# A change to a kernel

A Trainium2 kernel in raw Bass. Each change is traced through the code before it is run; then its result is given, and at the end why.

## The inputs

From the reference program:

~~~python
D_MODEL = 1024
BATCH = 1
SEQ = 256
DEPTH = 1
RWKV_WIDTH = D_MODEL // 2
RWKV_HEAD = 64
RWKV_HEADS = RWKV_WIDTH // RWKV_HEAD
DECAY_RANK = 64
AAA_RANK = 64
GATE_RANK = 128
RWKV_SPLITS = (RWKV_WIDTH, 2 * RWKV_WIDTH, 3 * RWKV_WIDTH,
               3 * RWKV_WIDTH + DECAY_RANK, 3 * RWKV_WIDTH + DECAY_RANK + AAA_RANK)
N_RWKV_COLS = 3 * RWKV_WIDTH + DECAY_RANK + AAA_RANK + GATE_RANK
LNX_EPS = 64e-5
S5_WIDTH = D_MODEL // 2
S5_GROUP = 16
S5_GROUPS = S5_WIDTH // S5_GROUP
S5_STATE = 64
STEP_MIN = 1e-3
STEP_MAX = 1e-1
N_IN_COLS = N_RWKV_COLS + S5_WIDTH + 2 * D_MODEL
D_FF = 256 * ((8 * D_MODEL // 3 + 255) // 256)
CONV_WIDTH = 3
NORM_EPS = 1e-6
DEPTH_2 = 2
CTX_LEN = 256
GRID_W = 64
GLA_HEADS = 4
GLA_KEY = D_MODEL // 2
GLA_VAL = D_MODEL
GLA_DK = GLA_KEY // GLA_HEADS
GLA_DV = GLA_VAL // GLA_HEADS
GLA_GATE_RANK = 16
GLA_TAU = 16.0
GLA_CHUNK = 64
MLA_HEADS = D_MODEL // 128
MLA_Q_RANK = 3 * D_MODEL // 8
MLA_KV_RANK = D_MODEL // 4
MLA_NOPE = 128
def setup_inputs(seed=0):
    out = dict(first_inputs(seed))
    for name, value in second_inputs(seed + 1).items():
        if name != "x":
            out[name + "_2"] = value
    return out
def setup_inputs(seed=0):
    import zlib
    import numpy as np
    out = dict(_drawn_inputs(seed))
    spreads = {}
    factors = {'b_gate': 8.0,
     'rwkv_w2': 8.0,
     'rwkv_lnx_b': 4.528,
     's5_a_re': 8.0,
     's5_b_glu': 8.0,
     'ffn_conv_b': 3.477,
     'ctx_2': 8.0,
     'c_ctx_2': 8.0,
     'b_ada_2': 6.305,
     'b_in_2': 8.0,
     'gla_wa_f_2': 8.0,
     'gla_ba_f_2': 44.443,
     'gla_wa_b_2': 8.0,
     'gla_ba_b_2': 33.67,
     'gla_norm_g_2': 8.0,
     'mla_q_norm_2': 8.0,
     'mla_kv_norm_2': 8.0,
     'mla_wuq_2': 8.0,
     'mla_wukv_2': 6.327,
     'mla_wo_2': 6.447,
     'conv_dw_2': 2.856,
     'conv_db_2': 8.0,
     'conv_ln_g_2': 35.404,
     'conv_ln_b_2': 64.0,
     'ffn_db_2': 8.0}
    for name, (base, spread) in spreads.items():
        noise = np.random.default_rng([zlib.crc32(name.encode()), seed]).standard_normal(out[name].shape)
        drawn = base * np.exp(spread * noise) if base else spread * noise
        out[name] = __import__('jax').numpy.asarray(drawn.astype(out[name].dtype))
    for name, factor in factors.items():
        out[name] = (out[name] * factor).astype(out[name].dtype)
    return out
~~~

## The kernel

This version passes the check below. Parts that the changes do not touch are left out, as marked.

~~~python
from contextlib import ExitStack
import numpy as np
import concourse.bass as bass
from concourse import mybir
P = 128
F32 = mybir.dt.float32
U32 = mybir.dt.uint32
ALU = mybir.AluOpType
ACT = mybir.ActivationFunctionType
AX_X = mybir.AxisListType.X
D = 1024
DT = D // P
TX = 256
# ... lines 14 to 25 left out
FT = FF1 // P
LAYERS = 2
# ... lines 28 to 34 left out
IN0 = dict(q=0, k=512, v=1024, r=2048, f=3072, b=3088, cq=3104, ckv=3488, kr=3744, ca=3808, cg=4832, gate=5856)
# ... lines 36 to 45 left out
RING = 6
WARM = 12
SLAB = 8
# ... lines 49 to 51 left out
def swapped(n):
    out = []
    for c in range(64):
        axis, half, f = c // 32, (c // 16) % 2, c % 16
# ... lines 56 to 67 left out
def shape_tables():
# ... lines 69 to 99 left out
    part = np.zeros((P, P))
    part[[64 * e + s for e in range(2) for s in swapped(64)], np.arange(P)] = 1
    return one, np.concatenate(mats + masks + [rope, twice.astype(np.float32), part.astype(np.float32)], 1)
ONE_NAMES = ["ident", "blk64", "low16 up16", "lowoff id64", "up64 upd64", "strips"]
# ... lines 104 to 149 left out
class Ffn:
    def __init__(self, tag, l, up, down, n, src, ready, z, zz, u, turns, down_turns, wsum, part):
        self.tag, self.l, self.up, self.down, self.hn, self.src, self.ready = tag, l, up, down, n // 2, src, ready
        self.z, self.zz, self.u, self.turns, self.down_turns, self.wsum, self.part = z, zz, u, turns, down_turns, wsum, part
    def key(self, m):
        return (self.tag, "up", m)
    def down_key(self, q):
        return (self.tag, "dn", q // len(DOWN), q % len(DOWN))
    def cols(self, c):
# ... lines 159 to 170 left out
        self.hn, self.wsum, self.part, self.seq = hn, wsum, part, seq
    def before(self, key, back=1):
# ... lines 173 to 176 left out
        self.sem, self.table, self.n = sem, table, 0
    def step(self, name=None):
        self.n += 1
        if name is not None:
            self.table[name] = (self.sem, self.n)
        return 1
def build(nc, t_in, out, known):
    table, stream, slab_last, job_of, slab_at = {}, [], {}, {}, {}
    ctx = ExitStack()
    with ctx:
        total = 53200
        sb = ctx.enter_context(nc.sbuf_tensor("sb", [P, total], F32))
        ps = ctx.enter_context(nc.psum_tensor("ps", [P, BANKS, 512], F32))
        sem = lambda n: ctx.enter_context(nc.semaphore(n))
        vector_steps, scalar_steps, pool_steps = sem("vector_steps"), sem("scalar_steps"), sem("pool_steps")
        tensor_jobs = sem("tensor_jobs")
        slab_loaded = [sem(f"slab_loaded{i}") for i in range(RING)]
        loaded = {n: sem("loaded_" + n) for n in ("x0", "x1", "par", "one", "rows1", "s5", "two0", "two1", "rowsl0", "rowsl1", "cond", "ctx")}
# ... lines 195 to 213 left out
        C = {n: one[:, i, :] for i, n in enumerate(ONE_NAMES)}
# ... lines 215 to 217 left out
        mod = alloc(LAYERS, 48, 2)
        X = alloc(DT, 512)
        eps_col = alloc(4)
        q_bias = alloc(LAYERS, 4)
        coef = alloc(LAYERS * 2, 2 * DT, 2)
        cond = alloc(DT, CONDW)
        base_top = top[0]
        def pc(key, i=0, n=1):
# ... lines 226 to 229 left out
        T, A, V, G = (Steps(x, table) for x in "TAVG")
        def step_of(step):
            if not known:
                return tensor_jobs, 1
            return names[known[step][0]], known[step][1]
        def at(step):
            return step_of(step)[1]
# ... lines 237 to 305 left out
        ffn1 = Ffn("f1", 0, "ffn_w_up", "ffn_w_down", TX, h, ("V", ("n3", "n", DT - 1)),
# ... lines 307 to 310 left out
        H = alloc(DT, 512)
# ... lines 312 to 328 left out
        S = alloc(2, GH, GDV)
# ... lines 330 to 339 left out
        Y = sb[:, b2_mark + 4864:b2_mark + 8960].rearrange("p (a b) -> p a b", b=512)
# ... lines 341 to 367 left out
        lnS = alloc(512)
        lnq = alloc(2, 512)
        gtc = alloc(DT, 512)
# ... lines 371 to 412 left out
        def open_job(key, hold=False):
            while jobs[0] % BANKS in held:
                jobs[0] += 1
            b = jobs[0] % BANKS
            jobs[0] += 1
            if hold:
                held.add(b)
            if b in bank_job:
                pe.wait_ge(*step_of(("free", bank_job[b])))
            bank_job[b] = key
            job_of[key] = b
            return ps[:, b, :]
        open_slabs = []
        def close_job(key):
            for s in open_slabs:
                slab_last[s] = ("job", key)
            open_slabs.clear()
            return T.step(("job", key))
# ... lines 431 to 435 left out
        def tile(name, l, r0, c):
            i = len(stream)
            stream.append((name, l, r0, c))
            s = i // SLAB
            if i % SLAB == 0:
                pe.wait_ge(slab_loaded[s % RING], 16 * (s // RING + 1))
            if i % SLAB == SLAB - 1:
                open_slabs.append(s)
            return ring[:, s % RING, i % SLAB, :]
        def tile4(name, l, r0, c):
# ... lines 446 to 450 left out
            first = tile(name, l, r0, c)
# ... lines 452 to 475 left out
        def v_block_sums(key, buf, free):
# ... lines 477 to 481 left out
            half = lambda s, q: ring[:, s % RING, 4 * q:4 * q + 4, :]
# ... lines 483 to 494 left out
            part_product(b, a11, src(0, 0), True).then_inc(tensor_jobs, T.step(("job", (key, "P1"))))
# ... lines 496 to 501 left out
            part_product(c, sums[0], turn(0), True).then_inc(tensor_jobs, T.step(("job", (key, "P5"))))
            pe.wait_ge(vector_steps, at(("S2", key)))
            pe.wait_ge(scalar_steps, at(("P1", key)))
            part_product(b, sums[1], turn(1), False).then_inc(tensor_jobs, T.step(("job", (key, "P6"))))
            a = open_job((key, "a"))[:, 0:hn]
            part_product(a, a12, src(1, 0), True).then_inc(tensor_jobs, T.step(("job", (key, "a"))))
            pe.wait_ge(vector_steps, at(("S3", key)))
            pe.wait_ge(scalar_steps, at(("P6", key)))
            part_product(b, a21, turn(2), False).then_inc(tensor_jobs, T.step(("job", (key, "P7"))))
            pe.wait_ge(vector_steps, at(("S4", key)))
            pe.wait_ge(scalar_steps, at(("P5", key)))
            part_product(c, sums[2], src(1, 1), False).then_inc(tensor_jobs, T.step(("job", (key, "c"))))
# ... lines 514 to 531 left out
            act.wait_ge(tensor_jobs, at(("job", (key, name))))
# ... lines 533 to 537 left out
            act.wait_ge(tensor_jobs, at(("job", (key, "b"))))
# ... lines 539 to 546 left out
            ve.wait_ge(tensor_jobs, at(("job", (key, "a"))))
# ... lines 548 to 551 left out
            ve.wait_ge(tensor_jobs, at(("job", (key, "c"))))
# ... lines 553 to 562 left out
        def t_pair(g, key, s, name, l, c1, c2, ready=None, first=False, product=part_product):
# ... lines 564 to 570 left out
            product(b, a11, src(0, 0), True).then_inc(tensor_jobs, T.step(("job", (key, "P1"))))
# ... lines 572 to 577 left out
            product(c, sums[0], turn(0), True).then_inc(tensor_jobs, T.step(("job", (key, "P5"))))
            pe.wait_ge(vector_steps, at(("S2", key)))
            pe.wait_ge(scalar_steps, at(("P1", key)))
            product(b, sums[1], turn(1), False).then_inc(tensor_jobs, T.step(("job", (key, "P6"))))
            a = open_job((key, "a"))[:, 0:hn]
            product(a, a12, src(1, 0), True).then_inc(tensor_jobs, T.step(("job", (key, "a"))))
            pe.wait_ge(vector_steps, at(("S3", key)))
            pe.wait_ge(scalar_steps, at(("P6", key)))
            product(b, a21, turn(2), False).then_inc(tensor_jobs, T.step(("job", (key, "P7"))))
            pe.wait_ge(vector_steps, at(("S4", key)))
            pe.wait_ge(scalar_steps, at(("P5", key)))
            product(c, sums[2], src(1, 1), False).then_inc(tensor_jobs, T.step(("job", (key, "c"))))
# ... lines 590 to 606 left out
        def a_pair_part(g, key, i, scale=1.0, bias=None):
            name, bk, read = UP_PARTS[i]
            old = g.before(key)
            act.wait_ge(tensor_jobs, at(("job", (key, name))))
# ... lines 611 to 619 left out
        def v_pair_parts(g, key, dst, scale=1.0, view=lambda x: x, then=None):
# ... lines 621 to 626 left out
                    ve.wait_ge(tensor_jobs, at(("job", (key, job))))
# ... lines 628 to 661 left out
                        ins.then_inc(tensor_jobs, T.step(("job", (f.tag, "dn", p, bk))))
# ... lines 663 to 677 left out
        def v_down_parts(f, p, dst, store=None, first_done=None):
            if p == 0:
                down_sums(f, 1)
            for q in (3 * p + 2, 3 * p + 3):
                if q < 12:
                    down_sums(f, q)
            got = {n_: ((f.tag, "dn", p, bk), x) for n_, bk, x in DOWN_BANKS}
            def ps_of(n_):
                key, x = got[n_]
                ve.wait_ge(tensor_jobs, at(("job", key)))
                return bank(key)[:, x * f.hn:(x + 1) * f.hn]
            def done(bk):
                table[("free", (f.tag, "dn", p, bk))] = ("V", V.n)
            def add(to, a, b):
                ve.wait_ge(vector_steps, V.n)
                ve.tensor_tensor(to, a, b, ALU.add).then_inc(vector_steps, V.step())
            def block(m, c, a, b, bk):
                add(dst(2 * p + m, c), a, b)
                table[(f.tag, "C", 2 * p + m, c)] = ("V", V.n)
                done(bk)
                if store is not None:
                    store(2 * p + m, c)
            p1, u = f.part[:, 0, :], f.part[:, 1, :]
            src = ps_of("P1")
            ve.wait_ge(vector_steps, V.n)
            ve.tensor_copy(p1, src).then_inc(vector_steps, V.step())
            block(0, 0, p1, ps_of("P2"), "A")
            add(u, p1, ps_of("P6"))
            add(p1, u, ps_of("P5"))
            block(0, 1, p1, ps_of("P3"), "C")
            if first_done is not None:
                first_done()
            add(u, u, ps_of("P7"))
            done("D")
            block(1, 1, u, ps_of("P5"), "B")
            block(1, 0, u, ps_of("P4"), "E")
            if p < 3:
                down_sums(f, 3 * p + 4)
        def project(key, name, l, ms, kt, rhs, n, ready=None):
            o = open_job(key)
            for i, c in enumerate(ms):
                for k in range(kt):
                    if ready is not None and i == 0:
                        pe.wait_ge(*step_of(ready(k)))
                    w = tile(name, l, k * P, c)
# ... lines 723 to 728 stand in the diff
                pe.wait_ge(*step_of(ready(k)))
                for j, (key, ms) in enumerate(jobs_):
                    for i, c in enumerate(ms):
                        w = tile(name, l, k * P, c)
                        ins = pe.matmul(o[j][:, i * n:(i + 1) * n], w, rhs(k), start=(k == 0 and i == 0), stop=(k == kt - 1), skip_group_check=True)
                        slab_done(ins, k == kt - 1)
                    if k == kt - 1:
                        ins.then_inc(tensor_jobs, T.step(("job", key)) if j < len(jobs_) - 1 else close_job(key))
        def bank(key):
            return ps[:, job_of[key], :]
        def ones_sum(key, src, kt, n, stat="ones"):
# ... lines 740 to 743 left out
        def a_norm(tag, src, ready=None):
            for k in range(DT):
                if ready is not None:
                    act.wait_ge(*step_of(ready(k)))
                act.activation(tmp8[:, k, :], src[:, k, :], ACT.Square).then_inc(scalar_steps, A.step((tag, "sq", k)))
            a_rstd(tag)
        def both_tables():
            act.add_instruction(mybir.InstLoadActFuncSet(name=nc.get_next_instruction_name(), engine=mybir.EngineType.Activation, act_func_set_id=LN_EXP_SET))
        def a_rstd(tag):
            both_tables()
            act.wait_ge(tensor_jobs, at(("job", (tag, "ms"))))
# ... lines 755 to 767 left out
        def v_norm(tag, src, dst, gain, resid=None):
# ... lines 769 to 778 left out
            ve.tensor_tensor(resid[:, k, :], resid[:, k, :], dst[:, k, :], ALU.add).then_inc(vector_steps, V.step((tag, "res", k)))
        def t_proj1(which, js):
            for j in js:
                c = (NRW if which == "u" else 0) + 2 * j * P
                project((which, j), "w_in", 0, [c, c + P], DT, lambda k: h[:, k, :], TX,
                        ready=(lambda k: ("n1", "n", k)) if (which, j) == ("u", 0) else None)
# ... lines 785 to 790 left out
                act.wait_ge(tensor_jobs, at(("job", (which, j))))
                act.copy(dst, bank((which, j)).rearrange("p (a b) -> p a b", b=TX)).then_inc(scalar_steps, A.step(("free", (which, j))))
        def a_gate1(j):
            act.wait_ge(tensor_jobs, at(("job", ("g", j))))
# ... lines 795 to 811 left out
                    act.wait_ge(tensor_jobs, at(("job", (n, j))))
# ... lines 813 to 816 left out
                act.wait_ge(tensor_jobs, at(("job", ("zg", j))))
# ... lines 818 to 829 left out
            act.wait_ge(tensor_jobs, at(("job", ("ss", 1))))
# ... lines 831 to 881 left out
                ve.wait_ge(tensor_jobs, at(("job", ("ss", j))))
# ... lines 883 to 911 left out
                ve.wait_ge(tensor_jobs, at(("job", ("bo", j))))
# ... lines 913 to 932 left out
                    act.wait_ge(tensor_jobs, at(("job", ("tr", n, tt))))
# ... lines 934 to 937 left out
        CHAIN = [("N2", "NdT", "Nd", "A"), ("N2T", "Nd", "NdT", "A"), ("Y", "N2", "Y", "V+"), ("N4", "N2T", "N2", "A"),
# ... lines 939 to 960 left out
                    ve.wait_ge(tensor_jobs, at(("job", ("gr", n, e))))
# ... lines 962 to 992 left out
        def a_chain(s, e):
            res, lh, rh, who = CHAIN[s]
            act.wait_ge(tensor_jobs, at(("job", ("ch", s, e))))
            act.copy(flat(mats(e, res)), bank(("ch", s, e))).then_inc(scalar_steps, A.step(("free", ("ch", s, e))))
            table[("m", s, e)] = table[("free", ("ch", s, e))]
        def v_chain(s, e):
            res, lh, rh, who = CHAIN[s]
            ve.wait_ge(tensor_jobs, at(("job", ("ch", s, e))))
# ... lines 1001 to 1003 left out
                ve.tensor_tensor(flat(mats(e, res)), flat(mats(e, res)), o, ALU.add).then_inc(vector_steps, V.step(("free", ("ch", s, e))))
# ... lines 1005 to 1038 left out
                act.wait_ge(tensor_jobs, at(("job", ("w", e))))
# ... lines 1040 to 1043 left out
                act.wait_ge(tensor_jobs, at(("job", ("tat", q))))
# ... lines 1045 to 1049 left out
                act.wait_ge(tensor_jobs, at(("job", ("u0", e))))
# ... lines 1051 to 1056 left out
        def t_serial():
            pe.wait_ge(scalar_steps, at(("free", ("u0", 1))))
            for c in range(4):
# ... lines 1060 to 1080 left out
                if c:
                    for m in range(RT):
                        pe.matmul(o[:, m * 64:(m + 1) * 64], ST[:, c, m, :], r4["Rt"][:, m, c * 64:(c + 1) * 64], start=(m == 0), stop=False,
                                  skip_group_check=True)
                for m in range(RT):
                    u = 4 * tt + m
                    for e, out_ in enumerate(HALVES):
                        y_ = o[out_, m * 64:(m + 1) * 64]
                        pe.matmul(y_, tm["v"][rows, tt, hcols(2 * m + e)], mats(e, "rk")[rows, u, :], start=(c == 0 and m == 0), stop=False,
                                  skip_group_check=True)
                    for e, out_ in enumerate(HALVES):
                        y_ = o[out_, m * 64:(m + 1) * 64]
                        ins = pe.matmul(y_, solved(c)[:, hcols(2 * m + e)], mats(e, "rb")[rows, u, :], start=False, stop=True,
                                        skip_group_check=True)
# ... lines 1095 to 1103 left out
                    ve.wait_ge(tensor_jobs, at(("job", ("us", c))))
# ... lines 1105 to 1107 left out
                    ve.wait_ge(tensor_jobs, at(("job", ("su", c))))
# ... lines 1109 to 1119 left out
                act.wait_ge(tensor_jobs, at(("job", ("y", c))))
# ... lines 1121 to 1125 left out
                act.wait_ge(tensor_jobs, at(("job", ("yv", j))))
# ... lines 1127 to 1143 left out
                ve.wait_ge(tensor_jobs, at(("job", ("ym", j))))
# ... lines 1145 to 1282 left out
                act.wait_ge(tensor_jobs, at(("job", ("bt", g))))
# ... lines 1284 to 1289 left out
            ve.wait_ge(tensor_jobs, at(("job", ("bu", s))))
# ... lines 1291 to 1293 left out
            ve.tensor_tensor(fwd2, bu, sin, ALU.mult).then_inc(vector_steps, V.step(("free", ("bu", s))))
# ... lines 1295 to 1303 left out
                ve.wait_ge(tensor_jobs, at(("job", ("ys", s // 4 - 1))))
# ... lines 1305 to 1318 left out
            ve.wait_ge(tensor_jobs, at(("job", ("ys", m))))
# ... lines 1320 to 1332 left out
                act.wait_ge(tensor_jobs, at(("job", ("gl", j))))
# ... lines 1334 to 1342 left out
        def t_merge1():
# ... lines 1344 to 1348 left out
            for j in range(4):
                project(("wo", j), "w_out", 0, [2 * j * P, (2 * j + 1) * P], DT, lambda k: mixin[:, k, :], TX,
                        ready=(lambda k: ("mi", k // 2)) if j == 0 else None)
# ... lines 1352 to 1364 left out
                ve.wait_ge(tensor_jobs, at(("job", ("bs", j))))
# ... lines 1366 to 1370 left out
                ve.wait_ge(tensor_jobs, at(("job", ("br", j))))
# ... lines 1372 to 1376 left out
            act.wait_ge(tensor_jobs, at(("job", (job, j))))
# ... lines 1378 to 1385 left out
        def t_ffn1():
            for m in range(FT):
                if m:
                    t_up_blocks(ffn1, m)
                else:
                    project(("up", m), "ffn_w_up", 0, [m * P, (FT + m) * P], DT, lambda k: h[:, k, :], TX,
                            ready=lambda k: ("n3", "n", k))
# ... lines 1393 to 1403 left out
        def a_ffn1():
            act.wait_ge(tensor_jobs, at(("job", ("up", 0))))
# ... lines 1406 to 1410 left out
            for m in range(1, FT):
                a_up_part(ffn1, m, 0)
                if m >= 2:
                    a_center1(m - 1)
                for i in range(1, 4):
                    a_up_part(ffn1, m, i)
                a_gelu1(m - 1)
                a_up_close(ffn1, m)
                if m == ADA_OUT:
                    a_ada(0)
            a_center1(FT - 1)
# ... lines 1422 to 1427 stand in the diff
            a_rstd("n4")
        def a_center1(m):
            e = m % 2
            if m >= 2:
                act.wait_ge(vector_steps, at(("cv", m - 2)))
            if m:
                act.wait_ge(vector_steps, at(("C12", ffn1.key(m))))
                act.wait_ge(scalar_steps, at(("free", (ffn1.key(m), "b"))))
            for g in range(2):
                act.activation(zb[e][:, g, :], zf[e][:, g, 2:TX + 2], ACT.Identity, bias=pc("conv_b", g * FT + m),
# ... lines 1438 to 1477 left out
        def t_ada(l, j):
# ... lines 1479 to 1482 left out
            for k in range(DT):
                w = tile4("w_ada_2", l, k * P, j * 512)
                q = 32 * (k % 4)
                ins = pe.matmul(o[q:q + 32, :], cond[:, k, c0:c0 + 32], w, start=(j == 0 and k < 4), stop=(j == ADA - 1 and k >= 4),
                                skip_group_check=True)
# ... lines 1488 to 1504 left out
        def v_ada_tr(l):
            ve.wait_ge(tensor_jobs, at(("job", ("adt", l))))
            for i in range(4):
                m_ = mod[:, l].rearrange("p (j i) c -> p j i c", i=4)[:, :, i, :]
                b = pc(("b_ada", l), 0, 48).rearrange("p (j i) -> p j i", i=4)[:, :, i:i + 1].to_broadcast([P, ADA, 2])
                ve.tensor_tensor(m_, bank(("adt", l))[:, 2 * ADA * i:2 * ADA * (i + 1)].rearrange("p (j c) -> p j c", c=2), b,
                                 ALU.add).then_inc(vector_steps, V.step(("free", ("adt", l))))
            ve.wait_ge(vector_steps, V.n)
# ... lines 1513 to 1518 stand in the diff
                act.wait_ge(*step_of(ready(k)))
                for c in range(n // TX):
                    act.activation(H[:, k, c * TX:(c + 1) * TX], X[:, k, c * TX:(c + 1) * TX], ACT.Identity,
                                   bias=mod[:, l, 3 * part * DT + k, c:c + 1],
                                   scale=mod[:, l, (3 * part + 1) * DT + k, c:c + 1]).then_inc(scalar_steps, A.step(("H", l, part, k)))
# ... lines 1524 to 1530 stand in the diff
            for m in range(0, 4, 2):
                if n == 512:
                    t_pair(g, ("qp", l, m), s, "w_in_2", l, IN0["q"] + m * P, IN0["q"] + (m + 1) * P)
                else:
                    for e in range(2):
                        project(("q", l, m + e), "w_in_2", l, [IN0["q"] + (m + e) * P], DT, hr(n), n)
                if m == 0:
                    t_gate2(l, "c")
            for j in range(4):
                t_pair(g, ("vp", l, j), s, "w_in_2", l, IN0["v"] + 2 * j * P, IN0["v"] + (2 * j + 1) * P, product=turned_product)
        def token_pairs(a):
            return a.rearrange("p (a b) -> p a b", b=P)
        def a_gla_in(l, n):
            g = in_pairs[l]
            for m in range(2):
# ... lines 1546 to 1548 left out
                act.activation(kT[:, m, :], bank(("k", l, m)), ACT.Identity, bias=pc(("b_in", l, "k"), m)).then_inc(scalar_steps, A.step(("free", ("k", l, m))))
# ... lines 1550 to 1553 left out
            act.activation(kT[:, 3, 0:TX], bank((key, "b"))[:, 0:TX], ACT.Identity, bias=b[1]).then_inc(scalar_steps, A.step(("free", (key, "b"))))
# ... lines 1555 to 1576 left out
        def v_gla_in(l, n):
# ... lines 1578 to 1602 left out
            for j in range(4):
# ... lines 1604 to 1608 left out
                cols = slice(2 * j * P, (2 * j + 2) * P)
# ... lines 1610 to 1638 left out
        def a_gate2_steps(l, ph, parts):
            w = 2048 // parts
            def step(i):
                cols = gate_tmp(ph)[:, i * w:(i + 1) * w]
                if i == 0:
                    both_tables()
                act.wait_ge(scalar_steps, A.n)
                act.activation(cols, cols, ACT.Exp, scale=-1.0).then_inc(scalar_steps, A.step())
                act.wait_ge(scalar_steps, A.n)
                act.activation(cols, cols, ACT.Ln, bias=eps_col[:, 2:3]).then_inc(scalar_steps, A.step(("lsg", l, ph)))
# ... lines 1649 to 1905 left out
        def v_gla_S(l, u, ph, i, d, tt):
            if needs(l, ph, i)[1]:
# ... lines 1908 to 1914 left out
                nxt = ("c", 1) if (ph, i) == ("c", 0) else (("x", 0) if (ph, i) == ("c", 1) else ("x", 1))
# ... lines 1916 to 1988 left out
        def a_branch_0(l, n):
# ... lines 1990 to 1996 left out
            for key in g.seq:
                kind, _, m = key
# ... lines 1999 to 2016 left out
        def v_branch_0(l, n):
            g, hn = out_pairs[l], n // 2
            for i, key in enumerate(g.seq):
# ... lines 2020 to 2022 left out
                kind, _, m = key
# ... lines 2024 to 2050 left out
        def v_branch_c(l, n):
# ... lines 2052 to 2057 left out
            for i, m in enumerate((2, 4, 6)):
                pair_sums(g, i + 1)
                key = ("cp", l, m)
                def gated(e, c):
                    cols = slice(c * hn, (c + 1) * hn)
# ... lines 2063 to 2462 left out
        def t_branch_c(l, n):
# ... lines 2464 to 2471 left out
            for m in range(2):
                project(("br2", l, 2, m), "conv_wo_2", l, [m * P], DT, lambda k: acc(k)[:, 0:n], n,
                        ready=(lambda k: ("csilu", l, k)) if m == 0 else None)
# ... lines 2475 to 2514 left out
        def v_ln_sqsum(tag, n, k):
            ve.wait_ge(scalar_steps, at((tag, "sq", k)))
            ve.wait_ge(vector_steps, V.n)
            ve.tensor_tensor(lnS[:, 0:n], lnS[:, 0:n], lnq[:, k % 2, 0:n], ALU.add).then_inc(vector_steps, V.step((tag, "sqread", k)))
            table[(tag, "sqsum")] = table[(tag, "sqread", k)]
        def a_ln_rs(tag, n):
            both_tables()
            act.wait_ge(tensor_jobs, at(("job", (tag, "var"))))
            act.activation(lnS[:, 0:n], bank((tag, "var"))[:, 0:n], ACT.Ln, bias=eps_col[:, 0:1], scale=1.0 / D).then_inc(scalar_steps, A.step(("free", (tag, "var"))))
            act.wait_ge(scalar_steps, A.n)
            act.activation(lnS[:, 0:n], lnS[:, 0:n], ACT.Exp, scale=-0.5).then_inc(scalar_steps, A.step((tag, "rs")))
        def v_ln(tag, buf, n):
            ve.wait_ge(vector_steps, V.n)
            ve.wait_ge(tensor_jobs, at(("job", (tag, "mean"))))
            for k in range(DT):
                ve.scalar_tensor_tensor(out=buf(k)[:, 0:n], in0=bank((tag, "mean"))[:, 0:n], scalar=-1.0 / D, in1=buf(k)[:, 0:n],
                                                op0=ALU.mult, op1=ALU.add).then_inc(vector_steps, V.step((tag, "cen", k)))
                if k >= 3:
                    v_ln_sqsum(tag, n, k - 2)
            table[("free", (tag, "mean"))] = table[(tag, "cen", DT - 1)]
            for k in (DT - 2, DT - 1):
                v_ln_sqsum(tag, n, k)
            ve.wait_ge(scalar_steps, at((tag, "rs")))
            for k in range(DT):
                ve.tensor_tensor(buf(k)[:, 0:n], buf(k)[:, 0:n], lnS[:, 0:n], ALU.mult).then_inc(vector_steps, V.step((tag, "nrm", k)))
            ve.wait_ge(vector_steps, V.n)
        def t_ln_pivot(tag, n):
# ... lines 2542 to 2548 stand in the diff
            pe.wait_ge(vector_steps, at((tag, "sqsum")))
            ov = open_job((tag, "var"))
            pe.matmul(ov[:, 0:n], C["ones"], lnq[:, 0, 0:n], start=True, stop=False, skip_group_check=True)
            if fill is not None:
                fill()
            pe.wait_ge(vector_steps, at((tag, "cen", DT - 1)))
            pe.matmul(o[:, 0:n], C["ones"], X[:, DT - 1, 0:n], start=False, stop=True, skip_group_check=True).then_inc(
                tensor_jobs, T.step(("job", (tag, "delta"))))
            pe.wait_ge(scalar_steps, at((tag, "sq", DT - 1)))
            pe.matmul(ov[:, 0:n], C["ones"], gtc[:, DT - 1, 0:n], start=False, stop=True, skip_group_check=True).then_inc(
                tensor_jobs, close_job((tag, "var")))
        def a_ln_squares(tag, n, ks):
            for k in ks:
# ... lines 2562 to 2567 stand in the diff
            act.activation(lnq[:, 1, 0:n], bank((tag, "delta"))[:, 0:n], ACT.Square, scale=1.0 / D).then_inc(scalar_steps, A.step((tag, "delta2")))
            act.wait_ge(vector_steps, at((tag, "var")))
            act.activation(lnS[:, 0:n], lnq[:, 1, 0:n], ACT.Ln, bias=eps_col[:, 0:1]).then_inc(scalar_steps, A.step())
            act.wait_ge(scalar_steps, A.n)
            act.activation(lnS[:, 0:n], lnS[:, 0:n], ACT.Exp, scale=-0.5).then_inc(scalar_steps, A.step((tag, "rs")))
            if nxt is None:
                return
            a = coef[:, 2 * nxt[0] + nxt[1]]
            for k in range(DT):
                act.wait_ge(vector_steps, at((tag, "nrm", k)))
                for c in range(n // TX):
                    cols = slice(c * TX, (c + 1) * TX)
                    act.activation(H[:, k, cols], X[:, k, cols], ACT.Identity, bias=a[:, DT + k, c:c + 1],
                                   scale=a[:, k, c:c + 1]).then_inc(scalar_steps, A.step(("H", *nxt, k)))
        def v_coef(l, part, gain, beta):
# ... lines 2583 to 2585 left out
            ve.tensor_tensor(a[:, 0:DT, :], up, by(gain), ALU.mult).then_inc(vector_steps, V.step())
            ve.tensor_tensor(a[:, DT:2 * DT, :], up, by(beta), ALU.mult).then_inc(vector_steps, V.step())
            ve.wait_ge(vector_steps, V.n)
            ve.tensor_tensor(a[:, DT:2 * DT, :], a[:, DT:2 * DT, :], mod[:, l, 3 * part * DT:(3 * part + 1) * DT, :], ALU.add).then_inc(vector_steps, V.step(("coef", l, part)))
        def part_of(gate):
            return gate // 3
        def v_ln_close(l, n, jobname, gate, tag, gain, beta, nxt):
            paired = jobname == "wo2"
# ... lines 2594 to 2601 left out
            def out_pair(m, first_done=None):
                key = ("wp", l, m)
                col = lambda c: c if n == 512 else 0
                def resid(e, c):
                    ve.wait_ge(vector_steps, V.n)
                    x = X[:, m + e, c * hn:(c + 1) * hn]
                    ve.scalar_tensor_tensor(out=x, in0=gct[:, e, c * hn:(c + 1) * hn], scalar=mod[:, l, gate * DT + m + e, col(c):col(c) + 1],
                                            in1=x, op0=ALU.mult, op1=ALU.add).then_inc(vector_steps, V.step())
                v_pair_parts(g, key, lambda e, c: gct[:, e, c * hn:(c + 1) * hn], then=resid)
                if first_done is not None:
                    first_done()
                ve.wait_ge(tensor_jobs, at(("job", (key, "b"))))
                x = X[:, m + 1, 0:hn]
                ve.scalar_tensor_tensor(out=x, in0=bank((key, "b"))[:, 0:hn], scalar=mod[:, l, gate * DT + m + 1, 0:1],
                                        in1=x, op0=ALU.mult, op1=ALU.add).then_inc(vector_steps, V.step(("free", (key, "b"))))
# ... lines 2617 to 2624 left out
            def centred(k):
                table[(tag, "cen", k)] = ("V", V.n)
            def off_mean(k):
                ve.scalar_tensor_tensor(out=X[:, k, 0:n], in0=bank((tag, "delta"))[:, 0:n], scalar=-1.0 / D, in1=X[:, k, 0:n],
                                                op0=ALU.mult, op1=ALU.add).then_inc(vector_steps, V.step((tag, "off", k)))
# ... lines 2630 to 2632 left out
            def block_resid(m, c):
                ve.wait_ge(vector_steps, V.n)
                w = n // TX
                gain_ = mod[:, l, gate * DT + m, c if w == 2 else 0:(c if w == 2 else 0) + 1]
                x = X[:, m, f.cols(c)]
                ve.scalar_tensor_tensor(out=x, in0=f.part[:, 2, :], scalar=gain_, in1=x, op0=ALU.mult, op1=ALU.add).then_inc(vector_steps, V.step())
            for m in range(DT - 2):
# ... lines 2640 to 2643 left out
                elif not blocked:
                    v_resid(l, n, jobname, gate, m)
                elif m % 2 == 0:
                    v_down_parts(f, m // 2, lambda m, c: f.part[:, 2, :], block_resid)
                if m < PIVOT:
                    v_ln_sum(tag, Xk, n, m)
            ve.wait_ge(tensor_jobs, at(("job", (tag, "pivot"))))
            ve.wait_ge(vector_steps, V.n)
            for k in range(DT):
# ... lines 2653 to 2667 stand in the diff
                centred(DT - 1)
                sum_squares((DT - 2,))
            elif paired:
                sum_squares(range(1, DT - 2))
                out_pair(DT - 2, first_done=close_sixth)
                centred(DT - 1)
                sum_squares((DT - 2,))
            else:
# ... lines 2676 to 2680 left out
            ve.wait_ge(tensor_jobs, at(("job", (tag, "delta"))))
            ve.wait_ge(scalar_steps, at((tag, "delta2")))
            off_mean(0)
            ve.wait_ge(tensor_jobs, at(("job", (tag, "var"))))
            ve.scalar_tensor_tensor(out=lnq[:, 1, 0:n], in0=bank((tag, "var"))[:, 0:n], scalar=1.0 / D, in1=lnq[:, 1, 0:n],
                                            op0=ALU.mult, op1=ALU.subtract).then_inc(vector_steps, V.step((tag, "var")))
# ... lines 2687 to 2689 left out
            ve.wait_ge(scalar_steps, at((tag, "rs")))
            for k in range(DT):
                ve.wait_ge(vector_steps, at((tag, "off", k)))
                ve.tensor_tensor(X[:, k, 0:n], X[:, k, 0:n], lnS[:, 0:n], ALU.mult).then_inc(vector_steps, V.step((tag, "nrm", k)))
# ... lines 2694 to 2697 left out
            for k in range(DT - 1 if nxt is None else 0, DT):
                if nxt is not None:
                    ve.wait_ge(scalar_steps, at(("H", *nxt, k)))
                v_affine(tag, Xk, n, gain, beta, k)
            ve.wait_ge(vector_steps, V.n)
        def v_affine(tag, buf, n, gain, beta, k):
            ve.wait_ge(vector_steps, at((tag, "nrm", k)))
            ve.tensor_scalar(buf(k)[:, 0:n], buf(k)[:, 0:n], pc(gain, k), pc(beta, k), ALU.mult, ALU.add).then_inc(vector_steps, V.step((tag, "out", k)))
        def Xk(k):
            return X[:, k, :]
        def t_wout(l, n):
            for m in range(2):
                project(("wo2", l, m), "w_out_2", l, [m * P], DT, lambda k: Y[:, k, 0:n], n,
                        ready=(lambda k: ("Y", l, 2, k)) if m == 0 else None)
# ... lines 2712 to 2715 left out
        def v_resid(l, n, jobname, gate, m):
            ve.wait_ge(tensor_jobs, at(("job", (jobname, l, m))))
            for c in range(n // TX):
                ve.scalar_tensor_tensor(out=X[:, m, c * TX:(c + 1) * TX], in0=bank((jobname, l, m))[:, c * TX:(c + 1) * TX],
                                                scalar=mod[:, l, gate * DT + m, c:c + 1], in1=X[:, m, c * TX:(c + 1) * TX],
                                                op0=ALU.mult, op1=ALU.add).then_inc(vector_steps, V.step(("free", (jobname, l, m)) if c == n // TX - 1 else None))
        def t_ffn2(l, n):
            H_ready = lambda k: ("H", l, 1, k)
            blocked = "l%d" % l in BLOCKED
# ... lines 2725 to 2730 stand in the diff
                elif n == TX:
                    project(("fu", l, m), "ffn_wup_2", l, [m * P, (FT + m) * P], DT, hr(n), n)
                else:
                    for g in range(2):
                        project(("fu", l, m, g), "ffn_wup_2", l, [(g * FT + m) * P], DT, hr(n), n)
                if l == 0 and m == ADA_OUT_2 + 1:
                    t_ada_tr(1)
            if blocked:
# ... lines 2739 to 2743 left out
            for m in range(DT):
                project(("fd", l, m), "ffn_wdown_2", l, [m * P], FT, lambda k: u2[:, k, 0:n], n,
                        ready=(lambda k: ("u2", l, k)) if m == 0 else None)
# ... lines 2747 to 2849 left out
        def _(tensor):
# ... lines 2851 to 2905 left out
        def _(scalar):
# ... lines 2907 to 2910 left out
            act.wait_ge(loaded["par"], at("loaded_par"))
# ... lines 2912 to 2923 left out
                if CHAIN[s][3] == "A":
                    for e in range(2):
                        a_chain(s, e)
            a_apply()
            a_y()
            a_merge1()
            a_norm("n3", xT, ready=lambda k: ("n2", "res", k))
            a_ffn1()
# ... lines 2932 to 2939 stand in the diff
                a_branch_0(l, n)
                a_mla(l, n)
                a_branch(l, n, 1, gtm, first=2)
                a_branch_c(l, n)
                for m in (2, 4, 6):
                    for i in range(4):
                        a_pair_part(mix_pairs[l], ("wp", l, m), i)
                        if m == 6 and i in (1, 2):
                            a_ln_squares(("l1", l), n, range(3 * i - 3, 3 * i))
# ... lines 2949 to 2952 left out
        def _(vector):
            nonlocal ve
            ve = vector
            ve.memset(C["ones"], 1.0).then_inc(vector_steps, V.step("ones"))
            ve.memset(eps_col[:, 0:1], EPS).then_inc(vector_steps, V.step())
            ve.memset(eps_col[:, 1:2], LNX_EPS).then_inc(vector_steps, V.step())
            ve.memset(eps_col[:, 2:3], 1.0).then_inc(vector_steps, V.step("consts"))
            ve.memset(pj[:, :, 0:1], 0.0).then_inc(vector_steps, V.step("zero_pj"))
            ve.wait_ge(loaded["par"], at("loaded_par"))
            ve.wait_ge(loaded["x0"], at("loaded_x0"))
            ve.wait_ge(loaded["x1"], at("loaded_x1"))
# ... lines 2964 to 3010 left out
        def _(gpsimd):
# ... lines 3012 to 3032 left out
        def _(sp):
# ... lines 3034 to 3115 left out
def kernel(**inputs):
# ... lines 3117 to 3119 left out
    _, stream, table = make(new, {}, 1024)
    nc, stream, _ = make(new, table, len(stream) // SLAB)
# ... lines 3122 to 3125 left out
~~~

## The check

Each version is built for the chip and then run in the instruction-level simulator with its race detector on. The run must end, and the outputs must be finite and agree with the reference within bounds. A version can fail by a data race, a semaphore race, a deadlock, NaN or inf, wrong values, a read of memory that it has not written, or a refusal by the build. The simulator fills memory that was never written with NaN and refuses most reads of bytes that still belong to an earlier tile.

## Change 1, to the kernel above

~~~diff
--- before.py
+++ after.py
@@ -723,6 +723,17 @@
                     ins = pe.matmul(o[:, i * n:(i + 1) * n], w, rhs(k), start=(k == 0), stop=(k == kt - 1))
                     slab_done(ins, i == len(ms) - 1 and k == kt - 1)
             ins.then_inc(tensor_jobs, close_job(key))
+        def project_halves(jobs_, name, l, ready):
+            o = [open_job(key) for key, _ in jobs_]
+            w = [[tile(name, l, k * P, c) for _, c in jobs_] for k in range(DT)]
+            for c in (1, 0):
+                cols = slice(c * TX, (c + 1) * TX)
+                for k in range(DT):
+                    pe.wait_ge(*step_of(ready(k, c)))
+                    for j, (key, _) in enumerate(jobs_):
+                        ins = pe.matmul(o[j][:, cols], w[k][j], H[:, k, cols], start=(k == 0), stop=(k == DT - 1), skip_group_check=True)
+                        if k == DT - 1 and c == 0:
+                            ins.then_inc(tensor_jobs, T.step(("job", key)) if j < len(jobs_) - 1 else close_job(key))
         def project_across(jobs_, name, l, kt, rhs, n, ready):
             o = [open_job(key) for key, _ in jobs_]
             for k in range(kt):
@@ -1422,6 +1433,9 @@
             a_gelu1(FT - 1)
             act.wait_ge(tensor_jobs, at(("job", ("n3", "ms"))))
             for m in range(DT):
+                if m == DT - 2:
+                    act.wait_ge(tensor_jobs, at(("job", (ffn1.key(FT - 1), "b"))))
+                    a_mod_half(1, range(4))
                 for c in range(2):
                     act.wait_ge(vector_steps, at(("f1", "C", m, c)))
                 act.activation(tmp8[:, m, :], mixed[:, m, :], ACT.Square).then_inc(scalar_steps, A.step(("n4", "sq", m)))
@@ -1513,6 +1527,14 @@
             for part in range(2):
                 a0 = (3 * part + 1) * DT
                 ve.tensor_scalar(mod[:, l, a0:a0 + DT, :], mod[:, l, a0:a0 + DT, :], 1.0, None, ALU.add).then_inc(vector_steps, V.step(("mod", l)))
+        def a_mod_half(c, ks):
+            act.wait_ge(vector_steps, at(("mod", 0)))
+            act.wait_ge(loaded["ctx"], at("loaded_ctx"))
+            cols = slice(c * TX, (c + 1) * TX)
+            for k in ks:
+                act.activation(H[:, k, cols], X[:, k, cols], ACT.Identity, bias=mod[:, 0, k, c:c + 1],
+                               scale=mod[:, 0, DT + k, c:c + 1]).then_inc(scalar_steps, A.step(("Hc", 0, 0, k, c)))
+                table[("H", 0, 0, k)] = table[("Hc", 0, 0, k, c)]
         def a_mod(l, part, n, ready):
             act.wait_ge(vector_steps, at(("mod", l)))
             for k in range(DT):
@@ -1524,7 +1546,10 @@
         def hr(n):
             return lambda k: H[:, k, 0:n]
         def t_gla_in(l, n):
-            project_across([(("k", l, m), [IN0["k"] + m * P]) for m in range(2)], "w_in_2", l, DT, hr(512), 512, lambda k: ("H", l, 0, k))
+            if True:
+                project_halves([(("k", l, m), IN0["k"] + m * P) for m in range(2)], "w_in_2", l, lambda k, c: ("Hc", l, 0, k, c))
+            else:
+                project_across([(("k", l, m), [IN0["k"] + m * P]) for m in range(2)], "w_in_2", l, DT, hr(512), 512, lambda k: ("H", l, 0, k))
             g, s = in_pairs[l], in_src[l]
             t_pair(g, ("kp", l, 2), s, "w_in_2", l, IN0["k"] + 2 * P, IN0["k"] + 3 * P, first=True)
             project(("lr", l), "w_in_2", l, ["lr"], DT, hr(512), 512)
@@ -2542,7 +2567,59 @@
             pe.wait_ge(vector_steps, at((tag, "sum")))
             o = open_job((tag, "pivot"))
             pe.matmul(o[:, 0:n], C["ones"], lnS[:, 0:n], start=True, stop=True).then_inc(tensor_jobs, close_job((tag, "pivot")))
+        def t_ln_close_halves(tag, fill):
+            for c in (1, 0):
+                cols = slice(c * TX, (c + 1) * TX)
+                o = open_job((tag, "delta", c))
+                pe.wait_ge(vector_steps, at((tag, "rest", c)))
+                pe.matmul(o[:, cols], C["ones"], lnS[:, cols], start=True, stop=False, skip_group_check=True)
+                pe.matmul(o[:, cols], C["ones"], X[:, DT - 1, cols], start=False, stop=True, skip_group_check=True).then_inc(
+                    tensor_jobs, close_job((tag, "delta", c)))
+                o = open_job((tag, "var", c))
+                pe.wait_ge(vector_steps, at((tag, "sqsum", c)))
+                pe.wait_ge(scalar_steps, at((tag, "sq", DT - 1, c)))
+                pe.matmul(o[:, cols], C["ones"], lnq[:, 0, cols], start=True, stop=False, skip_group_check=True)
+                pe.matmul(o[:, cols], C["ones"], gtc[:, DT - 1, cols], start=False, stop=True, skip_group_check=True).then_inc(
+                    tensor_jobs, close_job((tag, "var", c)))
+                if c and fill is not None:
+                    fill()
+        def a_ln_close_halves(tag, nxt, ks):
+            a_ln_squares(tag, 512, [k for k in ks if k < DT - 2])
+            half = lambda c: slice(c * TX, (c + 1) * TX)
+            a = coef[:, 2 * nxt[0] + nxt[1]]
+            def square(k, c):
+                act.wait_ge(vector_steps, at((tag, "cen", k, c)))
+                act.activation(gtc[:, k, half(c)], X[:, k, half(c)], ACT.Square).then_inc(scalar_steps, A.step((tag, "sq", k, c)))
+            def delta2(c):
+                act.wait_ge(tensor_jobs, at(("job", (tag, "delta", c))))
+                act.activation(lnq[:, 1, half(c)], bank((tag, "delta", c))[:, half(c)], ACT.Square, scale=1.0 / D).then_inc(scalar_steps, A.step((tag, "delta2", c)))
+            def root(c):
+                act.wait_ge(vector_steps, at((tag, "var", c)))
+                act.activation(lnS[:, half(c)], lnq[:, 1, half(c)], ACT.Ln, bias=eps_col[:, 0:1]).then_inc(scalar_steps, A.step())
+                act.wait_ge(scalar_steps, A.n)
+                act.activation(lnS[:, half(c)], lnS[:, half(c)], ACT.Exp, scale=-0.5).then_inc(scalar_steps, A.step((tag, "rs", c)))
+            def modulate(k, c):
+                act.wait_ge(vector_steps, at((tag, "nrm", k, c)))
+                act.activation(H[:, k, half(c)], X[:, k, half(c)], ACT.Identity, bias=a[:, DT + k, c:c + 1],
+                               scale=a[:, k, c:c + 1]).then_inc(scalar_steps, A.step(("Hc", *nxt, k, c)))
+                table[("H", *nxt, k)] = table[("Hc", *nxt, k, c)]
+            square(DT - 2, 1)
+            square(DT - 2, 0)
+            square(DT - 1, 1)
+            both_tables()
+            delta2(1)
+            square(DT - 1, 0)
+            root(1)
+            delta2(0)
+            for k in range(DT):
+                modulate(k, 1)
+                if k == 3:
+                    root(0)
+            for k in range(DT):
+                modulate(k, 0)
         def t_ln_close(tag, n, fill=None):
+            if n == 512:
+                return t_ln_close_halves(tag, fill)
             pe.wait_ge(vector_steps, at((tag, "rest")))
             o = open_job((tag, "delta"))
             pe.matmul(o[:, 0:n], C["ones"], lnS[:, 0:n], start=True, stop=False, skip_group_check=True)
@@ -2562,6 +2639,8 @@
                 act.wait_ge(vector_steps, at((tag, "cen", k)))
                 act.activation(gtc[:, k, 0:n], X[:, k, 0:n], ACT.Square).then_inc(scalar_steps, A.step((tag, "sq", k)))
         def a_ln_close(tag, n, nxt, ks=range(DT)):
+            if n == 512:
+                return a_ln_close_halves(tag, nxt, ks)
             a_ln_squares(tag, n, ks)
             both_tables()
             act.wait_ge(tensor_jobs, at(("job", (tag, "delta"))))
@@ -2653,15 +2732,75 @@
                 off_pivot(k)
             ve.wait_ge(vector_steps, V.n)
             ve.tensor_tensor(lnS[:, 0:n], X[:, 4, 0:n], X[:, 5, 0:n], ALU.add).then_inc(vector_steps, V.step())
-            def close_sixth():
-                centred(DT - 2)
-                ve.wait_ge(vector_steps, V.n)
-                ve.tensor_tensor(lnS[:, 0:n], lnS[:, 0:n], X[:, DT - 2, 0:n], ALU.add).then_inc(vector_steps, V.step((tag, "rest")))
             def sum_squares(ks):
                 for k in ks:
                     ve.wait_ge(scalar_steps, at((tag, "sq", k)))
                     ve.wait_ge(vector_steps, V.n)
                     ve.tensor_tensor(lnq[:, 0, 0:n], gtc[:, 0, 0:n] if k == 1 else lnq[:, 0, 0:n], gtc[:, k, 0:n], ALU.add).then_inc(vector_steps, V.step((tag, "sqsum")))
+            half = lambda c: slice(c * TX, (c + 1) * TX)
+            def rest_half(c):
+                ve.wait_ge(vector_steps, V.n)
+                table[(tag, "cen", DT - 1, c)] = ("V", V.n)
+                ve.tensor_tensor(lnS[:, half(c)], lnS[:, half(c)], X[:, DT - 2, half(c)], ALU.add).then_inc(vector_steps, V.step((tag, "rest", c)))
+                ve.wait_ge(scalar_steps, at((tag, "sq", DT - 2, c)))
+                ve.tensor_tensor(lnq[:, 0, half(c)], lnq[:, 0, half(c)], gtc[:, DT - 2, half(c)], ALU.add).then_inc(vector_steps, V.step((tag, "sqsum", c)))
+            def sixth_halves():
+                for c in range(2):
+                    table[(tag, "cen", DT - 2, c)] = ("V", V.n)
+            def resid_halves(m, c):
+                block_resid(m, c)
+                if (m, c) == (DT - 1, 1):
+                    rest_half(1)
+            def off_half(k, c):
+                ve.scalar_tensor_tensor(out=X[:, k, half(c)], in0=bank((tag, "delta", c))[:, half(c)], scalar=-1.0 / D, in1=X[:, k, half(c)],
+                                        op0=ALU.mult, op1=ALU.add).then_inc(vector_steps, V.step((tag, "off", k, c)))
+                table[("free", (tag, "delta", c))] = table[(tag, "off", k, c)]
+            def var_half(c):
+                ve.wait_ge(scalar_steps, at((tag, "delta2", c)))
+                ve.wait_ge(tensor_jobs, at(("job", (tag, "var", c))))
+                ve.scalar_tensor_tensor(out=lnq[:, 1, half(c)], in0=bank((tag, "var", c))[:, half(c)], scalar=1.0 / D, in1=lnq[:, 1, half(c)],
+                                        op0=ALU.mult, op1=ALU.subtract).then_inc(vector_steps, V.step((tag, "var", c)))
+                table[("free", (tag, "var", c))] = table[(tag, "var", c)]
+            def norm_half(c, beside=None):
+                for k in range(DT):
+                    ve.wait_ge(scalar_steps, at((tag, "rs", c)))
+                    ve.wait_ge(vector_steps, at((tag, "off", k, c)))
+                    ve.tensor_tensor(X[:, k, half(c)], X[:, k, half(c)], lnS[:, half(c)], ALU.mult).then_inc(vector_steps, V.step((tag, "nrm", k, c)))
+                    if k + 3 < DT:
+                        off_half(k + 3, c)
+                    if k == 1 and beside is not None:
+                        beside()
+                table[(tag, "nrm", DT - 1)] = table[(tag, "nrm", DT - 1, c)]
+            if n == 512:
+                sum_squares(range(1, DT - 2))
+                if paired:
+                    def first():
+                        sixth_halves()
+                        rest_half(1)
+                    out_pair(DT - 2, first_done=first)
+                else:
+                    v_down_parts(f, DT // 2 - 1, lambda m, c: f.part[:, 2, :], resid_halves, first_done=sixth_halves)
+                rest_half(0)
+                ve.wait_ge(tensor_jobs, at(("job", (tag, "delta", 1))))
+                off_half(0, 1)
+                var_half(1)
+                off_half(1, 1)
+                off_half(2, 1)
+                norm_half(1, lambda: var_half(0))
+                ve.wait_ge(tensor_jobs, at(("job", (tag, "delta", 0))))
+                for k in range(3):
+                    off_half(k, 0)
+                norm_half(0)
+                for k in range(DT):
+                    ve.wait_ge(scalar_steps, at(("Hc", *nxt, k, 0)))
+                    table[(tag, "nrm", k)] = table[(tag, "nrm", k, 0)]
+                    v_affine(tag, Xk, n, gain, beta, k)
+                ve.wait_ge(vector_steps, V.n)
+                return
+            def close_sixth():
+                centred(DT - 2)
+                ve.wait_ge(vector_steps, V.n)
+                ve.tensor_tensor(lnS[:, 0:n], lnS[:, 0:n], X[:, DT - 2, 0:n], ALU.add).then_inc(vector_steps, V.step((tag, "rest")))
             if blocked:
                 sum_squares(range(1, DT - 2))
                 v_down_parts(f, DT // 2 - 1, lambda m, c: f.part[:, 2, :], block_resid, first_done=close_sixth)
@@ -2725,6 +2864,8 @@
             for m in range(FT):
                 if blocked and m:
                     t_up_blocks(ffn2[l], m)
+                elif m == 0 and n == 512:
+                    project_halves([(("fu", l, m, g), (g * FT + m) * P) for g in range(2)], "ffn_wup_2", l, lambda k, c: ("Hc", l, 1, k, c))
                 elif m == 0:
                     project_across([(("fu", l, m), [m * P, (FT + m) * P])] if n == TX else [(("fu", l, m, g), [(g * FT + m) * P]) for g in range(2)],
                                    "ffn_wup_2", l, DT, hr(n), n, H_ready)
@@ -2932,8 +3073,10 @@
             for l in range(LAYERS):
                 n = 512 if l == 0 else TX
                 if l == 0:
-                    act.wait_ge(loaded["ctx"], at("loaded_ctx"))
-                    a_mod(l, 0, 512, lambda k: ("n4", "res", k))
+                    a_mod_half(1, range(4, DT))
+                    for k in range(DT):
+                        act.wait_ge(vector_steps, at(("n4", "res", k)))
+                        a_mod_half(0, (k,))
                 a_gla_in(l, n)
                 a_gla(l)
                 a_gla_out(l, n)
~~~

### Trace

1. Hunks in order.
- H1: new `project_halves`: one PSUM bank per job, all 16 `tile` calls first, matmuls over column half c = 1 then c = 0 of `H`.
- H2: in `a_ffn1`, at m = 6, a wait on job `(ffn1.key(FT - 1), "b")` and writes of `H[:, 0:4, 256:512]`.
- H3: new `a_mod_half`, keys `("Hc", 0, 0, k, c)`, overwrites `("H", 0, 0, k)`.
- H4: `t_gla_in` calls `project_halves` under `if True`, with keys `("Hc", l, 0, k, c)`.
- H5, H6: `t_ln_close_halves` and `a_ln_close_halves`, taken when n == 512; banks `(tag, "delta", c)`, `(tag, "var", c)`; `lnS`, `lnq`, `gtc`, `X`, `H` by halves.
- H7: halved Vector close in `v_ln_close` for n == 512.
- H8: `t_ffn2` m = 0, n = 512 uses `project_halves`.
- H9: layer 0's `a_mod` replaced by `a_mod_half` calls.

2. `project_halves` flags and slabs. Bank j gets columns 256:512 for k = 0..7, `start` at k = 0, then columns 0:256 with `start` again. The Trainium skill, page "PSUM — Partial Sum Buffer", states that the first-matmul flag clears a bank's bits but keeps its data. The c = 1 group is complete before the second clear, so both halves stay valid. The 16 tiles span two or three slabs of 8, within `RING = 6`. `close_job` on the last matmul (c = 0, k = 7, j = 1) records `slab_last` for every slab in `open_slabs`, so the ring slots are released after their last read. `slab_done` is not called here; its body is left out.

3. Who defines each `Hc` key? `step_of` indexes `known[step]`, so a missing key fails the second `make`.
- `("Hc", 0, 0, k, 1)`: H2 for k = 0..3, H9 for k = 4..7. `("Hc", 0, 0, k, 0)`: the H9 loop.
- `("Hc", 0, 1, k, c)`: `modulate` for `("l1", 0)`, n = 512.
- `("Hc", 1, 0, k, c)`: `modulate` in layer 0's second close, n = 512, with nxt presumably (1, 0); the call is left out.
- Layer 1 has n = 256 and keeps the old path and `H_ready`.
The `("H", …)` aliases end on the c = 0 step, the later Scalar count, which also covers c = 1. `(tag, "nrm", k)` is set just before `v_affine` uses it. No printed use lacks a writer.

4. Early `H` write, H2. `H` is allocated after `ffn1` is declared, and whether it overlays first-stage buffers is decided in left-out lines. The change adds a wait on the last up-projection job before writing k = 0..3 and defers k = 4..7 until after `a_rstd("n4")`. `X[:, :, 256:512]` is read behind `loaded["ctx"]`, `mod` behind `("mod", 0)`. Could `("mod", 0)` lie behind the `("n4", "sq")` steps on Vector and hang? `a_ada(0)` runs at `m == ADA_OUT` inside the up loop, long before; the position of `v_ada_tr(0)` is left out.

5. Cycle check, halved close. Scalar order: sq(6,1), sq(6,0), sq(7,1), delta2(1), sq(7,0), root(1), delta2(0), modulate(0..3,1), root(0), the rest. Vector order: rest 1, rest 0, off(0,1), var 1, norm 1 with var 0 after k = 1, norm 0. Tensor order: delta 1, var 1, fill, delta 0, var 0.
- `rest_half(1)` waits sq(6,1), which needs only the earlier `sixth_halves` count.
- var 0 waits delta2(0) and the var 0 job; delta2(0) precedes modulate(0,1), and sq(7,0) needs only the count recorded in `rest_half(0)`.
- root(0) follows modulate(3,1), whose nrm(3,1) follows var 0.
No cycle among these; the body of `fill` is left out.

6. Paired case: is `X[:, 7, 256:512]` final at `first`? In `out_pair`, `resid(e, c)` runs inside `v_pair_parts`, and the write after `first_done()` is `X[:, m + 1, 0:hn]`, half 0 only. So `rest_half(1)` records "cen" after half 1 is written, and `rest_half(0)` after half 0. Blocked case: `block(1, 1, …)` precedes `block(1, 0, …)`, and `resid_halves` fires at (7, 1), provided `f.cols(1)` is 256:512; its body is left out.

7. Bank `(tag, "delta", 1)`. The Trainium skill, same page, states that Scalar and Vector reads of one bank and quadrant at once collide, reads against reads included. The Scalar reader is `delta2(1)`, behind only the job wait. The old Vector code had three lines: wait job delta, `ve.wait_ge(scalar_steps, at((tag, "delta2")))`, `off_mean(0)`. The new code has `ve.wait_ge(tensor_jobs, at(("job", (tag, "delta", 1))))` directly followed by `off_half(0, 1)`, which reads `bank((tag, "delta", 1))[:, 256:512]`. The delta2 wait now stands in `var_half(1)`, one instruction too late.
Does an earlier Vector wait cover it? The latest Scalar wait is sq(6,0) in `rest_half(0)`. With a the count of sq(6,1): sq(6,0) = a+1, sq(7,1) = a+2, delta2(1) = a+3. Vector has seen a+1, short of a+3.
Does Scalar wait past `off_half(0, 1)` first? Before delta2(1) its latest Vector wait is `cen, 7, 1`, a count taken in `rest_half(1)`, earlier than off(0,1). Both engines are released by the same `tensor_jobs` value and read all 128 partitions of one bank with nothing between them. This is an unordered PSUM bank access, first at tag `("l1", 0)`, again in layer 0's second close.

8. Bank `(tag, "delta", 0)`. `off_half(k, 0)` follows `var_half(0)`, which waits delta2(0), so this bank is ordered. off(1,1) onwards follow `var_half(1)` and are ordered too. The var banks have one reader. The free keys end on off(7,c) and var c, after all readers.

9. `X` half c: `off_half(7, c)` comes after the var c job wait, which covers the delta matmul's read and, through the PE's wait, sq(7,c). sq(k ≤ 6) are covered by the sum waits. root(c) overwrites `lnS` after var c, which follows the delta job; nrm of half 1 touches other columns than root(0). `v_affine` waits `("Hc", …, k, 0)`, later than both modulate reads.

10. Same-engine neighbours. In `rest_half`, the `lnq[:, 0]` add follows the opening `ve.wait_ge(vector_steps, V.n)`, which covers `sum_squares`. nrm(k,c) waits off(k,c), defined three trips earlier or before the loop. Each new Vector op has at most one PSUM input, and all start at partition 0.

11. Weighing. Keys, flags and wait order hold on the printed lines. The overlay of `H` and the position of `("mod", 0)` rest on left-out lines. The one fault that the printed lines show lacks an ordering on every schedule: `off_half(0, 1)` against `delta2(1)` on one bank, where the passing code held a wait. How the detector treats two readers of a bank, the Trainium skill does not say, which leaves some room for a pass. The forecast is a PSUM bank conflict in layer 0's first close.

Verdict before the run: it fails with a data race (chance of passing: 27 in 100).

### Result

The version failed with a data race.

~~~text
PsumBankConflict: PSUM bank conflict (core 0): Activation READ(ps) and the earlier DVE READ(ps) both use PSUM bank 2, partitions 0-31, and nothing orders them: the earlier instruction is DVE instruction #1918 and engine Activation is only synchronized with DVE instructions through #1913.
Prior Instruction I-19513 : DVE TensorScalarPtr wait:S[tensor_jobs]>=823 out=[dt.float32@sb_set+9016:[[53200, 128], [1, 256]]] in=[dt.float32@ps_set+1280:[[4096, 128], [1, 256]], -0.0009765625, dt.float32@sb_set+9016:[[53200, 128], [1, 256]]] op0=AluOpType.mult reverse0=False op1=AluOpType.add reverse1=False apply_transpose=False is_tensor_scalar_addr=False is_scalar_tensor_tensor=True is_tensor_tensor_scan=False negate_second_output=False  update:S[vector_steps]++1
Current Instruction I-13907 : ACT Activation wait:S[tensor_jobs]>=823 out=[dt.float32@sb_set+34180:[[53200, 128], [1, 256]]] in=[dt.float32@ps_set+1280:[[4096, 128], [1, 256]], 0, 0.0009765625, 0] func=ActivationFunctionType.Square  update:S[scalar_steps]++1
~~~

## Trying a fix

Step 7 found this fault. I-19513 is `off_half(0, 1)` and I-13907 is `delta2(1)`: both wait `tensor_jobs>=823` and read `ps_set+1280`, bank 2, columns 256:512. Scalar is ordered only through Vector #1913, short of #1918. The missing `delta2` wait belongs before the first offset.

~~~diff
--- before.py
+++ after.py
@@ -2783,4 +2783,5 @@
                 rest_half(0)
                 ve.wait_ge(tensor_jobs, at(("job", (tag, "delta", 1))))
+                ve.wait_ge(scalar_steps, at((tag, "delta2", 1)))
                 off_half(0, 1)
                 var_half(1)
~~~

Every `off_half(k, 1)` now follows Scalar's read of that bank, in both layer 0 closes. `delta2(1)` waits only the delta 1 job, which needs nothing after `rest_half(1)` on Vector, so no cycle arises; `var_half(0)` already orders bank delta 0. No step count moves. The remaining risk is a second fault in the later halves, such as layer 0's second close or left-out readers of `H`. Chance of passing: 82 in 100.

The patched version passed the check.

The run confirms that the wait before `off_half(0, 1)` removes the conflict, and it shows no second fault in the simulator; the patched version was not run on a chip. It cures the fault. The two reads of that bank can no longer overlap, and the `delta2` wait in `var_half(1)` becomes redundant. Bank `(tag, "delta", 0)` needs no mending, because `var_half(0)` precedes its offsets.

## Why change 1 failed

Two engines may not use one PSUM bank in the same 32-partition quadrant without an order. The Trainium skill, page "PSUM — Partial Sum Buffer", counts reads against reads too. Before the change, the `delta2` wait before `off_mean(0)` protected the pair.

On a chip, when the reads overlap, that page reports `PSUM_COLLISION`, status 1004, and mostly wrong data for the readers (not run here).

The trace in hindsight. Step 7 decided it, with the right pair, bank and missing wait; its counts a+1 and a+3 recount correctly. Steps 2, 3, 4, 5 and 6 rested partly on left-out lines (`slab_done`, nxt, the overlay of `H`, `v_ada_tr(0)`, `fill`, `f.cols`); step 6 also relied on the unprinted body of `v_pair_parts`. Step 3's sentence that layer 1 "keeps the old path" is false as written: it holds for layer 1's closes and for `t_ffn2`, but `if True` in `t_gla_in` sends layer 1 through `project_halves` too, with the keys `("Hc", 1, 0, k, c)` that the same step lists. That did not change the forecast. The patched version keeps all that code and passes, which settles those doubts for the simulator. The message settles step 11's doubt: two readers of one bank count as a conflict. It does not name the tag, so "first at tag `("l1", 0)`" is likely, not confirmed. The trace named no second fault, and the run showed none.

To carry over. When a closing sequence is split or reordered and ScalarE and VectorE both read one PSUM bank after the same TensorE job, check that in the new order some wait, direct or through another engine, still puts one engine's read after the other's wherever they share a quadrant of that bank.
